# A change to a kernel

A Trainium2 kernel in raw Bass. Each change is traced through the code before it is run; then its result is given, and at the end why.

## The inputs

From the reference program:

~~~python
D_MODEL = 1024
BATCH = 1
SEQ = 512
DEPTH = 2
HEAD_DIM = 64
N_GROUP_HEADS = 4
GROUP_WIDTH = N_GROUP_HEADS * HEAD_DIM
MIX_WIDTH = 4 * GROUP_WIDTH
MLA_Q_RANK = 256
MLA_KV_RANK = 128
MLA_NOPE = 64
MLA_ROPE = 32
MLA_V = 64
SWA_KV_HEADS = 2
SWA_WINDOW = 128
IDX_HEADS = 8
IDX_DIM = 32
DSA_TOPK = 256
FOX_HEADS = 4
D_FF = 4 * D_MODEL
ROPE_THETA = 10000.0
Q_BLOCK = 128
EPS = 1e-6
IN_SPLITS = (
    MLA_Q_RANK, MLA_KV_RANK, MLA_ROPE,
    GROUP_WIDTH, SWA_KV_HEADS * HEAD_DIM, SWA_KV_HEADS * HEAD_DIM,
    GROUP_WIDTH, GROUP_WIDTH, GROUP_WIDTH, IDX_HEADS * IDX_DIM, IDX_DIM, IDX_HEADS,
    GROUP_WIDTH, GROUP_WIDTH, GROUP_WIDTH, FOX_HEADS,
)
IN_WIDTH = sum(IN_SPLITS)
DEPTH_2 = 1
DN_HEADS = 8
DN_DK = 128
DN_DV = 128
DN_QK_WIDTH = DN_HEADS * DN_DK
DN_WIDTH = DN_HEADS * DN_DV
CONV_K = 4
CHUNK = 64
DIL_CONFIGS = ((128, 1), (512, 4), (2048, 16))
HEADS_PER_GROUP = 4
ATTN_HEADS = HEADS_PER_GROUP * len(DIL_CONFIGS)
ATTN_HEAD_DIM = 64
def setup_inputs(seed=0):
    out = dict(first_inputs(seed))
    for name, value in second_inputs(seed + 1).items():
        if name != "x":
            out[name + "_2"] = value
    return out
def setup_inputs(seed=0):
    import zlib
    import numpy as np
    out = dict(_drawn_inputs(seed))
    spreads = {}
    factors = {'mla_q_norm': 8.0,
     'mla_kv_norm': 5.834,
     'swa_sinks': 8.0,
     'fox_b_f': 2.816,
     'norm_w_2': 6.739,
     'ada_b_2': 7.878,
     'a_log_2': 2.984,
     'dn_norm_w_2': 8.0,
     'final_norm_w_2': 2.79}
    for name, (base, spread) in spreads.items():
        noise = np.random.default_rng([zlib.crc32(name.encode()), seed]).standard_normal(out[name].shape)
        drawn = base * np.exp(spread * noise) if base else spread * noise
        out[name] = __import__('jax').numpy.asarray(drawn.astype(out[name].dtype))
    for name, factor in factors.items():
        out[name] = (out[name] * factor).astype(out[name].dtype)
    return out
~~~

## The kernel

This version passes the check below. Parts that the changes do not touch are left out, as marked.

~~~python
import itertools
from contextlib import ExitStack, contextmanager
import numpy as np
import concourse.bass as bass
from concourse import mybir
F32 = mybir.dt.float32
F32R = mybir.dt.float32r
BF16 = mybir.dt.bfloat16
ACT = mybir.ActivationFunctionType
ALU = mybir.AluOpType
AX_X = mybir.AxisListType.X
P = 128
S = 512
D = 1024
T = S // P
KD = D // P
# ... lines 17 to 61 left out
class WeightRing:
    def __init__(self, nc, ctx):
# ... lines 64 to 67 left out
        self.split = ctx.enter_context(nc.semaphore("weights_split"))
        self.items_done = ctx.enter_context(nc.semaphore("items_done"))
        self.restart([])
    def restart(self, items):
# ... lines 72 to 74 left out
    def send(self, sp, end):
        last = min(len(self.items), RING + (end - 1 + SPLIT_RING if end else 0))
        while self.sent < last:
            i = self.sent
            if i >= RING:
                sp.wait_ge(self.split, i - RING + 1)
# ... lines 81 to 92 left out
    def low(self, dve, using):
        while self.n_low < min(len(self.items), using + SPLIT_RING):
            i, n = self.n_low, self.size(self.n_low)
            dve.wait_ge(self.rounded, i + 1)
            dve.tensor_tensor(self.pairs[:, i % SPLIT_RING, 1, 0:n], self.buf[:, i % RING, 0:n],
                              self.pairs[:, i % SPLIT_RING, 0, 0:n].bitcast(F32), ALU.subtract).then_inc(self.split, 1)
            self.n_low += 1
    def take(self, pe):
        i = self.taken
        self.taken += 1
        pe.wait_ge(self.split, i + 1)
# ... lines 104 to 114 left out
def stage(nc, names):
    with ExitStack() as ctx:
        sems = [ctx.enter_context(nc.semaphore(n)) for n in names.split()]
# ... lines 118 to 127 left out
def spread(ap, axis, n):
    ap = ap.unsqueeze(axis)
    shape = list(ap.shape)
    shape[axis] = n
    return ap.broadcast_to(shape)
def rope_tables():
    half = 32
# ... lines 135 to 139 left out
    ident = sb("ident", [P, P])
# ... lines 141 to 176 left out
def norm_and_turn(nc, psum, x, xn, gains, pair, ident, small, bias=None, work=None):
    ss, ms, root, rstd = (small[:, 4 * i:4 * i + 4] for i in range(4))
    with stage(nc, "squared mean_ready root_ready dve_own scaled turned shifted high low") as (
            squared, mean_ready, root_ready, dve_own, scaled, turned, shifted, high, low), nc.Block() as block:
        @block.scalar
        def _(act):
# ... lines 183 to 186 left out
            for k in range(KD):
# ... lines 188 to 190 left out
                else:
                    act.wait_ge(shifted, k + 1)
                    act.activation(pair[:, k, 0, :], work[:, k % 2, :], ACT.Copy).then_inc(high, 1)
        @block.vector
        def _(dve):
            own = Chain(dve, dve_own)
            dve.wait_ge(squared, T)
            dve.tensor_scalar(ms, ss, 1.0 / D, EPS, ALU.mult, ALU.add).then_inc(mean_ready, 1)
# ... lines 199 to 202 left out
            def rest(k):
                dve.wait_ge(high, k + 1)
                if bias is None:
                    dve.scalar_tensor_tensor(out=pair[:, k, 1, :], in0=psum[:, k, :], scalar=gains[:, k:k + 1],
                                             in1=pair[:, k, 0, :].bitcast(F32), op0=ALU.mult,
                                             op1=ALU.subtract).then_inc(low, 1)
                else:
                    dve.tensor_tensor(pair[:, k, 1, :], work[:, k % 2, :], pair[:, k, 0, :].bitcast(F32),
                                      ALU.subtract).then_inc(low, 1)
            for k in range(KD):
# ... lines 213 to 218 left out
                dve.tensor_scalar(work[:, k % 2, :], psum[:, k, :], gains[:, k:k + 1], bias[:, k:k + 1],
                                  ALU.mult, ALU.add).then_inc(shifted, 1)
# ... lines 221 to 231 left out
def split_operand(nc, source, pair, n):
    with stage(nc, "high low") as (high, low), nc.Block() as block:
# ... lines 234 to 238 left out
        def _(dve):
            for k in range(n):
                dve.wait_ge(high, k + 1)
                dve.tensor_tensor(pair[:, k, 1, :], source(k), pair[:, k, 0, :].bitcast(F32),
                                  ALU.subtract).then_inc(low, 1)
# ... lines 244 to 247 left out
RUN = 8
TURN, VALUES, FINISH, FLIP, STORE = 2, 3, 7, 8, 9
def attention(nc, psum, jobs, stores, ident, ident_half, probs, probs_t, o_rows, stats, sems, besides=None):
    (scored, found, shifted, powered, turned, copied_act, copied_dve, valued, normed, flipped, stored, stored_low,
     dve_own, act_own, besides_done) = sems
# ... lines 253 to 259 left out
    with nc.Block() as block:
        @block.tensor
        def _(pe):
            def scores(p):
# ... lines 264 to 271 left out
                for j in pair:
                    first = jobs[j].width - jobs[j].mask.shape[1]
# ... lines 274 to 289 left out
            def values(p):
# ... lines 291 to 293 left out
                for j in (2 * p, 2 * p + 1):
# ... lines 295 to 300 left out
                    col = 64 * (j % RUN)
# ... lines 302 to 322 left out
        def _(dve):
# ... lines 324 to 343 left out
            def finish(run):
# ... lines 345 to 355 left out
                dve.tensor_tensor(by_job(o_rows[:, run % 2, :]), by_job(psum[:, OUT + run % 2, :]),
                                  spread(stats[:, 2, js], 2, 64), ALU.mult).then_inc(normed, 1)
            def store_low(run):
                dve.wait_ge(stored, run + 1)
                high, _, low = stores[run]
                dve.tensor_tensor(low, psum[:, OUT + run % 2, :], high.bitcast(F32), ALU.subtract).then_inc(stored_low, 1)
# ... lines 362 to 389 left out
        def _(act):
            own = Chain(act, act_own)
            def power(j):
# ... lines 393 to 398 left out
                act.activation(probs[:, j % PB, 0:job.width], psum[:, j % SB, 0:job.width], ACT.Exp,
                               bias=stats[:, 0, j:j + 1], scale=job.scale,
# ... lines 401 to 423 left out
def product_by_tokens(pe, psum, bank, weights, lhs, n_items, chunks, written=None):
# ... lines 425 to 450 left out
def rows(w, k0, kk, c0, c1):
# ... lines 452 to 457 left out
def output_products(nc, psum, x, weights, lhs, chunks, per_half, gate=None):
    start = weights.taken
    end = start + 2 * per_half
    with stage(nc, "summed gated") as (summed, gated), nc.Block() as block:
# ... lines 462 to 473 left out
        def _(dve):
            for c in range(2):
# ... lines 476 to 478 left out
                for t in range(T):
# ... lines 480 to 487 left out
                    dve.tensor_tensor(x[:, t, cols], prod, x[:, t, cols], ALU.add).then_inc(summed, 1)
def layers(nc, psum, x, weights, consts, norm1, w_in, mla_q_norm, mla_kv_norm, mla_w_uq, mla_w_ukv,
           swa_sinks, fox_b_f, w_out, norm2, w_up, w_down):
    ident, ones, causal, (ident_half, causal_half, window), gate_forms = consts
# ... lines 492 to 495 left out
    with nc.Fori(0, DEPTH) as l, ExitStack() as lay:
        def sb(name, shape, ctx=lay, dtype=F32):
            return ctx.enter_context(nc.sbuf_tensor(name, shape, dtype))
# ... lines 499 to 510 left out
        for half in range(2):
# ... lines 512 to 593 left out
def half_mlp(nc, psum, x, weights, turned_x, hidden, n, relu, square, per_half):
# ... lines 595 to 598 left out
    with stage(nc, "rectified squared high low summed") as (rectified, squared, high, low, summed), nc.Block() as block:
# ... lines 600 to 630 left out
        def _(dve):
            def rest(f):
                dve.wait_ge(high, f + 1)
                dve.tensor_tensor(hidden[:, f, 1, :], square[:, f % B, :], hidden[:, f, 0, :].bitcast(F32),
                                  ALU.subtract).then_inc(low, 1)
# ... lines 636 to 644 left out
            for c in range(2):
# ... lines 646 to 648 left out
                for t in range(T):
                    cols = slice(c * 512, (c + 1) * 512)
                    dve.tensor_tensor(x[:, t, cols], psum[:, 4 * c + t, :], x[:, t, cols], ALU.add).then_inc(summed, 1)
def rotate(dve, own, heads, tables, sines):
    n, half = heads.shape[1], heads.shape[3]
# ... lines 654 to 657 left out
    dve.tensor_tensor(heads[:, :, 0, :], heads[:, :, 0, :], sine[:, :, 1, :], ALU.subtract).then_inc(own.sem, 1)
# ... lines 659 to 729 left out
def latents(nc, psum, weights, proj, qa, ka, values, gates, gains, forget_bias, gate_forms, small, ident, rope,
# ... lines 731 to 745 left out
    with stage(nc, "squared mean_ready root_ready dve_own scaled turned gates_turned high low "
# ... lines 747 to 753 left out
        def _(act):
# ... lines 755 to 766 left out
            act.activation(gate_work[:, 1, :], gate_work[:, 1, :], ACT.Exp, scale=-1.0).then_inc(gate_exp, 1)
# ... lines 768 to 776 left out
        def _(dve):
            own = Chain(dve, dve_own)
            dve.wait_ge(squared, 2 * T)
            dve.tensor_scalar(ms[:, 0:4], ss[:, 0:4], 1.0 / QW, EPS, ALU.mult, ALU.add).then_inc(mean_ready, 1)
            dve.tensor_scalar(ms[:, 4:8], ss[:, 4:8], 1.0 / KW, EPS, ALU.mult, ALU.add).then_inc(mean_ready, 1)
# ... lines 782 to 788 left out
            for k in range(3):
                dve.wait_ge(high, k + 1)
                dve.scalar_tensor_tensor(out=latent_t[:, k, 1, :], in0=psum[:, k, :], scalar=gains[:, 16 + k:17 + k],
                                         in1=latent_t[:, k, 0, :].bitcast(F32), op0=ALU.mult,
                                         op1=ALU.subtract).then_inc(low, 1)
# ... lines 794 to 799 left out
            dve.tensor_scalar(gate_work[:, 1, :], gate_work[:, 1, :], 1.0, None, ALU.add).then_inc(gate_arg, 1)
# ... lines 801 to 820 left out
        def _(pool):
            def heads(ap, n):
                return ap.rearrange("p t (h c) -> p t h c", h=n)
            pool.tensor_copy(spread_f.rearrange("p t (h c) -> p t h c", h=4),
                             spread(values[:, :, f0:f0 + 4], 3, 32)).then_inc(repeated, 1)
            pool.tensor_copy(heads(ka[:], 4)[:, :, :, MLA_NOPE:MLA_DIM],
                             spread(proj[:, :, tok("kr"):tok("kr") + 32], 2, 4)).then_inc(repeated, 1)
# ... lines 828 to 832 left out
            pool.tensor_copy(heads(proj[:, :, 2 * P:3 * P], 4),
                             spread(proj[:, :, tok("ki"):tok("ki") + 32], 2, 4)).then_inc(repeated, 1)
        @block.tensor
        def _(pe):
# ... lines 837 to 848 left out
            pe.wait_ge(dve_own, 2)
# ... lines 850 to 857 left out
        for first, at in ((KI, 2 * P), (QI, tok("qi")), (CQ, tok("cq_")), (BK, 0), (BQ, tok("bq"))):
# ... lines 859 to 884 left out
def score_keys(nc, psum, values, turned, score, causal, relu):
# ... lines 886 to 889 left out
    with stage(nc, "scored rectified weighed") as (scored, rectified, weighed), nc.Block() as block:
# ... lines 891 to 907 left out
        def _(dve):
            for j, (t, h) in enumerate(todo):
# ... lines 910 to 912 left out
                dve.scalar_tensor_tensor(out=score[:, t, 0:w], in0=relu[:, j % B, 0:w],
                                         scalar=values[:, t, w0 + h:w0 + h + 1], in1=before, op0=ALU.mult,
                                         op1=ALU.add).then_inc(weighed, 1)
# ... lines 916 to 970 left out
H = 8
CONV = 4
CH = 128
N_CH = S // CH
# ... lines 975 to 977 left out
def norm_rows(nc, x, gain_row, work, small):
    gain, scaled_x = work[:, 0, :], work[:, 1:3, :]
    ss, ms, root, rstd = (small[:, 4 * i:4 * i + 4] for i in range(4))
    with stage(nc, "gain_landed squared mean_ready root_ready dve_own") as (
# ... lines 982 to 995 left out
        def _(dve):
            own = Chain(dve, dve_own)
            dve.wait_ge(squared, T)
            dve.tensor_scalar(ms, ss, 1.0 / D, EPS, ALU.mult, ALU.add).then_inc(mean_ready, 1)
# ... lines 1000 to 1005 left out
def second_constants(nc, decay_mask, level_masks, pick, window_incl, residues):
    with stage(nc, "filled masked") as (filled, masked), nc.Block() as block:
# ... lines 1008 to 1019 left out
        def _(pool):
# ... lines 1021 to 1026 left out
            for i, s in enumerate(LEVELS):
                half = level_masks[:, i, :].rearrange("p (j a w) -> p j a w", a=2, w=s)[:, :, 1, :]
# ... lines 1029 to 1034 left out
def modulation(nc, psum, weights, a, ident, ones, work, cols, conv_cols, modulated, gate_row, head_vecs, n_ada):
    vec_rows, conv_rows, silu_c, silu_pair, gate_bias, mod_rows = work
    n_cols = 41
    with stage(nc, "landed conv_landed bias_landed head_landed cleared turned dve_own silu_ready high low "
# ... lines 1039 to 1075 left out
        def _(act):
            act.wait_ge(dve_own, 2)
# ... lines 1078 to 1087 left out
        def _(dve):
# ... lines 1089 to 1094 left out
            for k in range(KD):
                dve.wait_ge(high, k + 1)
                dve.scalar_tensor_tensor(out=silu_pair[:, k, 1, :], in0=ones[:], scalar=silu_c[:, k:k + 1],
                                         in1=silu_pair[:, k, 0, :].bitcast(F32), op0=ALU.mult,
                                         op1=ALU.subtract).then_inc(low, 1)
# ... lines 1100 to 1110 left out
def conv_projection(nc, psum, weights, turned_x, parts, rows, conv_cols, pick, head_vecs, work, end, keep):
    before, squares, soft = work
# ... lines 1113 to 1118 left out
    with stage(nc, "copied convolved activated squared summed dve_own rows_exp rows_log "
# ... lines 1120 to 1148 left out
        def _(act):
# ... lines 1150 to 1165 left out
            act.activation(soft[:, 1, :], soft[:, 1, :], ACT.Exp, scale=-1.0).then_inc(rows_exp, 1)
            act.activation(head_vecs[:, 2:3], head_vecs[:, 0:1], ACT.Exp).then_inc(rows_exp, 1)
# ... lines 1168 to 1170 left out
            act.activation(rows[:, 0, :], psum[0:H, BETA, :], ACT.Sigmoid).then_inc(beta_ready, 1)
# ... lines 1172 to 1177 left out
        def _(dve):
            own = Chain(dve, dve_own)
            dve.memset(before[:, :, 0:3], 0.0).then_inc(zeroed, 1)
            weights.low(dve, start - 1)
            for c in range(CHUNKS):
# ... lines 1183 to 1187 left out
                for j in (1, 2):
                    own(dve.scalar_tensor_tensor(out=acc, in0=b[:, j:j + S], scalar=conv_cols[:, 24 * j + c:24 * j + c + 1],
                                                 in1=acc, op0=ALU.mult, op1=ALU.add))
                dve.scalar_tensor_tensor(out=b[:, 3:3 + S], in0=b[:, 3:3 + S],
                                         scalar=conv_cols[:, 72 + c:73 + c], in1=acc, op0=ALU.mult,
                                         op1=ALU.add).then_inc(convolved, 1)
                if c >= 1 and c - 1 < 2 * H:
                    square(dve, c - 1)
            own(dve.tensor_scalar(soft[:, 0, :], psum[0:H, DECAY, :], head_vecs[:, 1:2], None, ALU.add))
            dve.scalar_tensor_tensor(out=soft[:, 1, :], in0=soft[:, 0, :], scalar=-1.0, in1=soft[:, 0, :],
                                     op0=ALU.mult, op1=ALU.max).then_inc(a_ready, 1)
            dve.wait_ge(rows_exp, 2)
            dve.tensor_scalar(soft[:, 1, :], soft[:, 1, :], 1.0, None, ALU.add).then_inc(a_ready, 1)
            own(dve.tensor_scalar(head_vecs[:, 3:4], head_vecs[:, 2:3], -1.0, None, ALU.mult))
            dve.wait_ge(rows_log, 1)
            own(dve.scalar_tensor_tensor(out=soft[:, 0, :], in0=soft[:, 0, :], scalar=0.0, in1=soft[:, 1, :],
                                         op0=ALU.max, op1=ALU.add))
            own(dve.tensor_scalar(rows[:, 1, :], soft[:, 0, :], head_vecs[:, 3:4], None, ALU.mult))
def normalize_and_spread(nc, psum, parts, rows, ident, k_tok, v_tok, tok_cols, last_decay, work,
# ... lines 1207 to 1213 stand in the diff
                   "rows_turned") as (
            dve_own, q_done, root_ready, spread_done, scaled, k_turned, stored_act, stored_dve, rows_exp, lasts_ready,
            rows_turned), nc.Block() as block:
        @block.scalar
# ... lines 1218 to 1227 stand in the diff
                    h = i % H
                    out = (k_tok if i < H else v_tok)[:, :, h * P:(h + 1) * P]
                    act.activation(out, psum[:, i % 4, :].rearrange("p (t c) -> p t c", t=T), ACT.Copy
                                   ).then_inc(stored_act, 1)
        @block.vector
        def _(dve):
# ... lines 1234 to 1246 stand in the diff
                dve.wait_ge(spread_done, c + 1)
                if c < H:
                    dve.scalar_tensor_tensor(out=channels(c), in0=channels(c), scalar=float(P) ** -0.5,
                                             in1=psum[:, 4 + c % 3, :], op0=ALU.mult, op1=ALU.mult).then_inc(scaled, 1)
                else:
                    dve.tensor_tensor(channels(c), channels(c), psum[:, 4 + c % 3, :], ALU.mult).then_inc(scaled, 1)
            for i in range(16):
                dve.wait_ge(k_turned, i + 1)
                if i % 2 == 1:
                    h = i % H
# ... lines 1257 to 1268 stand in the diff
                pe.matmul(psum[:, 4 + c % 3, :], ident[0:16, c:c + 1].broadcast_to([16, P]), norms[:, 1, :], start=True,
                          stop=True).then_inc(spread_done, 1)
            for i in range(16):
                if i < H:
# ... lines 1273 to 1275 left out
                        pe.wait_ge(stored_act, (i - 4) // 2 + 1)
                    else:
                        pe.wait_ge(stored_dve, (i - 4) // 2 + 1)
                for t in range(T):
                    mm = pe.transpose(psum[:, i % 4, t * P:(t + 1) * P], channels(H + i)[:, t * P:(t + 1) * P], ident[:])
# ... lines 1281 to 1292 stand in the diff
        if name in programs:
            next(programs[name], None)
    for program in programs.values():
        for _ in program:
            pass
# ... lines 1298 to 1300 left out
def delta_order():
    lead = ("form dense form dense dense out dense dense base dense base dense base dense form dense base dense form "
            "dense out base dense dense base dense base dense base dense back dense dense dense dense dense").split()
    unit = "level dense base level dense level dense base level dense base level dense"
    period = (unit + " " + unit + " read dense read base dense products dense products dense").split()
    follow = "dense base back dense form dense form dense out".split()
# ... lines 1307 to 1314 left out
def delta(nc, psum, weights, turned_x, spilled, staging, q_t, k_t, k_tok, v_tok, rows, tok_cols, last_decay,
          decay_mask, level_masks, ident, work, scratch, n_dense):
    lt, attn, x_m, x_t, y, eg, lms, state, blocks, inverse, inverse_t, outer, beta = work
    beta_rows, block_rows, image_m, image_t = scratch
    dec, vb = y, eg
    G, HG = 2, 4
    N = T * G
    NH = H
    READ, OUT, ADDED, DENSE, SLOTS = 3, 4, 5, 6, 3
# ... lines 1324 to 1326 left out
    def heads(ap):
        return ap.rearrange("p (h c) -> p h c", h=HG)
    def column(hh):
        return slice(hh * P, (hh + 1) * P)
# ... lines 1331 to 1336 left out
    def updated(i):
        return HG * min(i, G * (T - 1))
    with stage(nc, "blank beta_out beta_in formed argued decayed exp_ready lower_ready attn_ready q_decayed blocks_out "
                   "blocks_in inverted inverse_turned images_out images_in level_ready y_done y_copied z_done x_refined "
                   "refined v_ready k_ready k_decayed solved stored dve_own read_state u_ready products o_stored "
                   "state_ready chunk_done evicted spilled_0 spilled_1 spilled_2") as (
            blank, beta_out, beta_in, formed, argued, decayed, exp_ready, lower_ready, attn_ready, q_decayed, blocks_out,
            blocks_in, inverted, inverse_turned, images_out, images_in, level_ready, y_done, y_copied, z_done, x_refined,
            refined, v_ready, k_ready, k_decayed, solved, stored, dve_own, read_state, u_ready, products, o_stored,
# ... lines 1346 to 1349 left out
        def _(sp):
            def out():
                for t in range(T):
                    if t == 0:
                        sp.dma_start(beta_rows[:], rows[:, 0, :]).then_inc(beta_out, 16)
# ... lines 1355 to 1363 left out
                    sp.wait_ge(lower_ready, G * (t + 1))
# ... lines 1365 to 1372 left out
            def back():
                for t in range(T):
# ... lines 1375 to 1385 left out
                    sp.wait_ge(solved, G * t)
                    sp.wait_ge(refined, 2 * G * t)
# ... lines 1388 to 1408 left out
        def _(pe):
            def form():
                for i in range(N):
                    t, g = i // G, i % G
                    tile = slice(t * P, (t + 1) * P)
                    if i:
                        pe.wait_ge(attn_ready, i)
                        pe.wait_ge(exp_ready, i)
                    if t >= 2 and g == 0:
                        pe.wait_ge(stored, G * (t - 1))
# ... lines 1419 to 1428 left out
            def level():
                for i in range(N):
# ... lines 1431 to 1433 left out
                    for lv in range(2):
                        j = 2 * i + lv
                        pe.wait_ge(level_ready, j + 1)
                        if lv == 0:
                            pe.wait_ge(images_in, 32 * (t + 1))
                            pe.wait_ge(attn_ready, formed_before)
                            pe.wait_ge(exp_ready, formed_before)
# ... lines 1441 to 1451 left out
                        for hh in range(HG):
# ... lines 1453 to 1455 left out
                            mm = pe.matmul(psum[:, 2, column(hh)], y[:, column(hh)], x_t[:, c], start=True, stop=True)
# ... lines 1457 to 1461 left out
                    scaled_k = lt[:, (i % 4) * HG * P:(i % 4 + 1) * HG * P]
                    for hh in range(HG):
                        c = slice(at + hh * P, at + (hh + 1) * P)
                        pe.matmul(psum[:, 0, column(hh)], x_t[:, c], vb[:, column(hh)], start=True, stop=True)
                        mm = pe.matmul(psum[:, 1, column(hh)], scaled_k[:, column(hh)], x_t[:, c], start=True, stop=True)
                    mm.then_inc(solved, 1)
                    yield
            def scan():
                def read(i):
                    t, g = i // G, i % G
                    tile = slice(t * P, (t + 1) * P)
# ... lines 1473 to 1476 left out
                    for hh in range(HG):
                        mm = pe.matmul(psum[:, READ, column(hh)], k_t[:, HG * g + hh, tile], state[:, HG * g + hh, :],
                                       start=True, stop=True)
                    mm.then_inc(read_state, 1)
                    for hh in range(HG):
                        pe.matmul(psum[:, OUT, column(hh)], q_t[:, HG * g + hh, tile], state[:, HG * g + hh, :],
                                  start=(hh == 0), stop=False, skip_group_check=True)
                def products_of(i):
                    t, g = i // G, i % G
# ... lines 1486 to 1494 left out
                    for hh in range(HG):
                        h = HG * g + hh
                        hc = slice(h * P, (h + 1) * P)
                        at = (i % 4) * HG * P + hh * P
                        mm = pe.matmul(psum[:, OUT, column(hh)], attn[:, at:at + P], v_tok[:, t, hc], start=(t == 0),
                                       stop=True, skip_group_check=True)
                    for hh in range(HG):
                        h = HG * g + hh
                        hc = slice(h * P, (h + 1) * P)
                        if t < T - 1:
                            mm = pe.matmul(psum[:, ADDED, column(hh)], k_tok[:, t, hc], v_tok[:, t, hc], start=True,
                                           stop=True)
                    mm.then_inc(products, 1)
                for i in range(N):
                    if i >= G:
# ... lines 1510 to 1529 left out
                                if kk % 2:
                                    yield
            woven(order, form=form(), level=level(), scan=scan(), dense=dense())
        @block.scalar
# ... lines 1534 to 1544 stand in the diff
                    for step in range(BASE_STEPS):
                        if step == BASE_STEPS - 1:
                            act.wait_ge(inverted, t + 1)
                            if t:
                                act.wait_ge(images_out, 32 + 2 * 16 * NB * t)
# ... lines 1550 to 1552 left out
            def level():
                for i in range(N):
                    t, g = i // G, i % G
                    for lv in range(2):
                        act.wait_ge(y_done, 2 * i + lv + 1)
                        for hh in range(HG):
                            h = HG * g + hh
                            copy = act.activation(y[:, column(hh)], psum[:, 0, column(hh)], ACT.Copy,
                                                  scale=tok_cols[:, 0, t, h:h + 1])
# ... lines 1562 to 1565 left out
                    tile = slice(t * P, (t + 1) * P)
                    act.activation(v_tok[:, t, HG * g * P:HG * (g + 1) * P], psum[:, 0, :], ACT.Copy)
                    act.activation(k_t[:, HG * g:HG * (g + 1), tile], heads(psum[:, 1, :]), ACT.Copy).then_inc(stored, 1)
                    yield
            def scan():
                for i in range(N):
                    t, g = i // G, i % G
                    yield
                    act.wait_ge(products, i + 1)
                    act.activation(v_tok[:, t, HG * g * P:HG * (g + 1) * P], psum[:, OUT, :],
# ... lines 1576 to 1597 left out
        def _(dve):
            own = Chain(dve, dve_own)
            dve.memset(x_m, 0.0).then_inc(blank, 1)
            dve.memset(x_t, 0.0).then_inc(blank, 1)
            def form():
                for i in range(N):
                    t, g = i // G, i % G
                    slot = slice((i % 4) * HG * P, (i % 4 + 1) * HG * P)
# ... lines 1606 to 1614 stand in the diff
                    dve.tensor_tensor(attn[:, slot], psum[:, 2, :], dec, ALU.mult).then_inc(attn_ready, 1)
                    yield
            def base():
                l, x = matrix(blocks), matrix(inverse)
                for t in range(T):
                    for step in range(BASE_STEPS):
                        if step == 0:
# ... lines 1622 to 1629 left out
                            own(dve.tensor_tensor(l, l, spread(beta[:, t, :], 1, SIZE), ALU.mult))
                        for j in range(4 * step, min(4 * step + 4, PIVOTS)):
                            below, left = SIZE - 1 - j, j + 1
                            part = outer[:, 0:below * left].rearrange("p (r c) -> p r c", r=below)
                            own(dve.tensor_tensor(part, spread(l[:, j, j + 1:SIZE], 2, left),
                                                  spread(x[:, j, 0:left], 1, below), ALU.mult))
                            step_done = dve.tensor_tensor(x[:, j + 1:SIZE, 0:left], x[:, j + 1:SIZE, 0:left], part,
                                                          ALU.subtract)
# ... lines 1638 to 1642 left out
            def level():
                for i in range(N):
                    at = slice(HG * P * (i % G), HG * P * (i % G + 1))
                    for lv in range(2):
                        yield
                        dve.wait_ge(z_done, 2 * i + lv + 1)
                        if lv == 0:
                            dve.tensor_tensor(x_m[:, at], x_m[:, at], psum[:, 1, :], ALU.subtract).then_inc(x_refined, 1)
                        dve.tensor_tensor(x_t[:, at], x_t[:, at], psum[:, 2, :], ALU.subtract).then_inc(refined, 1)
                        yield
                    yield
            def scan():
                for i in range(N):
                    t, g = i // G, i % G
                    c = slice(HG * P * g, HG * P * (g + 1))
                    if t:
                        dve.wait_ge(read_state, i - 1)
                        dve.tensor_tensor(v_tok[:, t, c], v_tok[:, t, c], psum[:, READ, :], ALU.subtract).then_inc(u_ready, 1)
                    yield
                    dve.wait_ge(products, i + 1)
                    for hh in range(HG):
                        h = HG * g + hh
                        added = psum[:, ADDED, column(hh)]
                        if t == T - 1:
                            continue
                        if t:
                            dve.scalar_tensor_tensor(out=state[:, h, :], in0=state[:, h, :],
                                                     scalar=last_decay[:, h, t:t + 1], in1=added, op0=ALU.mult,
                                                     op1=ALU.add).then_inc(state_ready, 1)
# ... lines 1672 to 1682 left out
        def _(pool):
            def decay_queries(i):
                t, g = i // G, i % G
                hs = slice(HG * g, HG * (g + 1))
                tile = slice(t * P, (t + 1) * P)
                pool.wait_ge(exp_ready, i + 1)
                pool.tensor_tensor(q_t[:, hs, tile], q_t[:, hs, tile], heads(eg), ALU.mult).then_inc(q_decayed, 1)
            def operands(i):
                t, g = i // G, i % G
                hs = slice(HG * g, HG * (g + 1))
                part = slice(HG * g * P, HG * (g + 1) * P)
# ... lines 1694 to 1702 left out
                pool.wait_ge(q_decayed, G * min(i // G + 2, T))
# ... lines 1704 to 1708 left out
                pool.tensor_tensor(heads(slot), kk, spread(tok_cols[:, 2, t, hs], 2, P), ALU.mult).then_inc(k_ready, 1)
                pool.wait_ge(k_ready, i + 1)
                pool.tensor_tensor(kk, kk, spread(tok_cols[:, 3, t, hs], 2, P), ALU.mult).then_inc(k_decayed, 1)
# ... lines 1712 to 1718 left out
def channel_products(nc, psum, weights, pair, chunks, epilogues, loads=None):
# ... lines 1720 to 1724 left out
    with stage(nc, "stored_act stored_dve dve_own loaded") as (stored_act, stored_dve, dve_own, loaded), nc.Block() as block:
# ... lines 1726 to 1742 left out
        def _(act):
            for c, e in enumerate(epilogues):
# ... lines 1745 to 1749 left out
        def _(dve):
            own = Chain(dve, dve_own)
            for c, e in enumerate(epilogues):
# ... lines 1753 to 1768 left out
def second_part(nc, psum, x, weights, consts, a):
    ident, ones, causal, (ident_half, causal_half, window), gate_forms = consts
    with ExitStack() as all2:
        def sb(name, shape, ctx=all2, dtype=F32):
            return ctx.enter_context(nc.sbuf_tensor(name, shape, dtype))
# ... lines 1774 to 1780 left out
        items.append(rows(win, 0, KD, COL_2["beta"], COL_2["beta"] + 16))
# ... lines 1782 to 1786 left out
        weights.restart(items + out_items)
# ... lines 1788 to 1797 left out
        with ExitStack() as ctx:
            norm_rows(nc, x, a["final_norm"].rearrange("(o d) -> o d", o=1), sb("norm_work", [P, 3, D], ctx), small)
            work = (sb("vec_rows_2", [64, P], ctx), sb("conv_rows", [96, P], ctx), sb("silu_c", [P, KD], ctx),
                    sb("silu_pair", [P, KD, 2, P], ctx, F32R), sb("gate_bias", [P, D], ctx),
                    sb("mod_rows", [P, 2 * D], ctx))
            modulation(nc, psum, weights, a, ident, ones, work, cols, conv_cols, modulated, gate_row, head_vecs, n_ada)
# ... lines 1804 to 1809 left out
        scratch = v_tok[:].rearrange("p t d -> p (t d)").rearrange("p (k s) -> p k s", k=H)
        with ExitStack() as conv:
            decay_mask = sb("decay_mask", [P, P], conv)
            level_masks = sb("level_masks", [P, len(LEVELS), P], conv)
            pick = sb("pick", [P, 31], conv)
# ... lines 1815 to 1822 stand in the diff
                              modulated[:, 0:8], turned_x, ident, small, bias=modulated[:, 8:16], work=scratch)
                with ExitStack() as c2:
                    conv_projection(nc, psum, weights, turned_x, (q_t, k_t, v_t), heads_rows, conv_cols, pick, head_vecs,
                                    (sb("before", [P, 3, S + 3], c2), scratch, sb("soft", [H, 2, S], c2)), n_conv,
                                    (x, x_kept))
# ... lines 1828 to 1834 stand in the diff
                        sb("inverse_cols", [P, D], ctx)[:], flat_v[:, 2560:3072], flat_v[:, 3072:3584],
                        (flat_v[:, 3584:4096], sb("lower_64", [P, 512], ctx)[:]),
                        flat_v[:, 1536:2560].rearrange("p (h c) -> p h c", h=H),
                        sb("blocks", [PROBLEMS + SIZE, SIZE * SIZE], ctx)[SIZE:],
                        sb("block_inverse", [PROBLEMS + SIZE, SIZE * SIZE], ctx)[SIZE:],
                        shared_rows[SIZE:].rearrange("p a s -> p (a s)"), sb("outer", [PROBLEMS + SIZE, 256], ctx)[SIZE:],
                        sb("block_beta", [PROBLEMS + SIZE, T, SIZE], ctx)[SIZE:])
                delta(nc, psum, weights, turned_x, spilled, v_t[:, 0:3, :], q_t, k_t, k_tok, v_tok, heads_rows, tok_cols,
                      last_decay, decay_mask, level_masks, ident, work,
# ... lines 1844 to 1868 left out
def gated_delta(nc, psum, o_tok, y_a, gate_a, y_pair, spilled, x, x_kept, cols, ident, o_stats):
    N_STATS = T * H
    junk = x
    with stage(nc, "z_landed gate_landed x_landed o_squared o_mean o_root o_scaled o_own z_ready gate_ready turned gated "
# ... lines 1873 to 1910 left out
        def _(dve):
            own = Chain(dve, o_own)
            dve.wait_ge(o_squared, N_STATS)
            dve.tensor_scalar(o_stats[:, 1, :], o_stats[:, 0, :], 1.0 / P, EPS, ALU.mult, ALU.add).then_inc(o_mean, 1)
            dve.wait_ge(o_root, 1)
            own(dve.reciprocal(o_stats[:, 3, :], o_stats[:, 2, :]))
            for t in range(T):
                o = o_tok[:, t, :].rearrange("p (h c) -> p h c", h=H)
                dve.tensor_tensor(o, o, spread(o_stats[:, 3, t * H:(t + 1) * H], 2, P), ALU.mult).then_inc(o_scaled, 1)
            def rest(h):
                dve.wait_ge(high, h + 1)
                dve.tensor_tensor(y_pair[:, h, 1, :], y_a[:, h, :], y_pair[:, h, 0, :].bitcast(F32),
                                  ALU.subtract).then_inc(low, 1)
# ... lines 1924 to 1931 left out
def dilated(nc, psum, weights, turned_x, free_chunks, merged, KB, window_incl, causal, residues, ident, ident_half,
# ... lines 1933 to 1980 left out
    with ExitStack() as c2:
# ... lines 1982 to 1984 left out
        with stage(nc, "logged z_ready turned dve_own powered spread_done weighed") as (
                logged, z_ready, turned, dve_own, powered, spread_done, weighed), nc.Block() as block:
            @block.scalar
            def _(act):
                act.activation(z, z, ACT.Silu).then_inc(z_ready, 1)
                act.activation(stats[:, 2, :], stats[:, 1, :], ACT.Ln).then_inc(logged, 1)
                act.wait_ge(dve_own, 3 + GROUPS + 2 + GROUPS)
                act.activation(lse[:], lse[:], ACT.Exp).then_inc(powered, 1)
# ... lines 1993 to 2021 left out
            def _(pe):
                pe.wait_ge(dve_own, 1)
                for g in range(GROUPS):
                    for b in range(T):
                        src = stats[:, 3, 16 * g + b:16 * g + b + 13:4]
# ... lines 2027 to 2035 left out
                pe.wait_ge(dve_own, 3 + GROUPS + 2 + GROUPS + 3 + GROUPS)
# ... lines 2037 to 2043 left out
def program(nc, a, out, first_only=False):
    with ExitStack() as ctx:
        def sb(name, shape, dtype=F32):
            return ctx.enter_context(nc.sbuf_tensor(name, shape, dtype))
        psum = ctx.enter_context(nc.psum_tensor("psum", [P, 8, 512], F32))
        x = sb("x_stream", [P, T, D])
# ... lines 2050 to 2084 left out
~~~

## The check

Each version is built for the chip and then run in the instruction-level simulator with its race detector on. The run must end, and the outputs must be finite and agree with the reference within bounds. A version can fail by a data race, a semaphore race, a deadlock, NaN or inf, wrong values, a read of memory that it has not written, or a refusal by the build. The simulator fills memory that was never written with NaN and refuses most reads of bytes that still belong to an earlier tile.

## Change 1, to the kernel above

~~~diff
--- before.py
+++ after.py
@@ -1207,7 +1207,8 @@
                          row_stats):
     SQ = 7
     norms, = row_stats
-    exps, lasts, restart = work
+    exps, lasts, restart, split = work
+    half = CH // 2
     def channels(c):
         return parts[c // H][:, c % H, :]
     with stage(nc, "dve_own q_done root_ready spread_done scaled k_turned stored_act stored_dve rows_exp lasts_ready "
@@ -1218,10 +1219,10 @@
         def _(act):
             act.wait_ge(q_done, 1)
             act.activation(norms[:, 0, :], norms[:, 0, :], ACT.Sqrt).then_inc(root_ready, 1)
-            act.wait_ge(lasts_ready, 1)
-            act.activation(exps[:, 0, :], rows[:, 1, :], ACT.Exp).then_inc(rows_exp, 1)
+            act.wait_ge(lasts_ready, 2)
+            act.activation(exps[:, 0, :], exps[:, 0, :], ACT.Exp).then_inc(rows_exp, 1)
             act.activation(exps[:, 1, :], exps[:, 1, :], ACT.Exp).then_inc(rows_exp, 1)
-            act.activation(lasts, lasts, ACT.Exp).then_inc(rows_exp, 1)
+            act.activation(lasts[:, 2 * T:3 * T], lasts[:, 2 * T:3 * T], ACT.Exp).then_inc(rows_exp, 1)
             for i in range(16):
                 act.wait_ge(k_turned, i + 1)
                 if i % 2 == 0:
@@ -1234,13 +1235,21 @@
             own = Chain(dve, dve_own)
             dve.tensor_scalar(norms[:, 0, :], psum[0:16, SQ, :], EPS, None, ALU.add).then_inc(q_done, 1)
             own(dve.memset(restart, 1.0))
-            own(dve.memset(restart.rearrange("p (n c) -> p n c", c=CH)[:, :, 0:1], 0.0))
+            own(dve.memset(restart.rearrange("p (n c) -> p n c", c=half)[:, :, 0:1], 0.0))
             own(dve.tensor_tensor_scan(exps[:, 0, :], restart, rows[:, 1, :], 0.0, ALU.mult, ALU.add))
             own(dve.tensor_copy(rows[:, 1, :], exps[:, 0, :]))
-            by_chunk = rows[:, 1, :].rearrange("p (n c) -> p n c", c=CH)
-            own(dve.tensor_copy(lasts.unsqueeze(2), by_chunk[:, :, CH - 1:CH]))
-            dve.tensor_tensor(exps[:, 1, :].rearrange("p (n c) -> p n c", c=CH),
-                              spread(lasts, 2, CH), by_chunk, ALU.subtract).then_inc(lasts_ready, 1)
+            own(dve.tensor_copy(split, exps[:, 0, :]))
+            own(dve.tensor_copy(lasts[:, 0:2 * T].unsqueeze(2),
+                                rows[:, 1, :].rearrange("p (n c) -> p n c", c=half)[:, :, half - 1:half]))
+            def part(ap, a):
+                return ap.rearrange("p (n a c) -> p n a c", a=2, c=half)[:, :, a, :]
+            first, second = lasts[:, 0:2 * T:2], lasts[:, 1:2 * T:2]
+            own(dve.tensor_tensor(part(split, 0), part(split, 0), spread(first, 2, half), ALU.subtract))
+            own(dve.tensor_tensor(part(exps[:, 0, :], 1), part(exps[:, 0, :], 1), spread(first, 2, half), ALU.add))
+            own(dve.tensor_copy(lasts[:, 3 * T:4 * T], first))
+            dve.tensor_tensor(lasts[:, 2 * T:3 * T], first, second, ALU.add).then_inc(lasts_ready, 1)
+            dve.tensor_tensor(exps[:, 1, :].rearrange("p (n c) -> p n c", c=CH), spread(second, 2, CH),
+                              split.rearrange("p (n c) -> p n c", c=CH), ALU.subtract).then_inc(lasts_ready, 1)
             dve.wait_ge(root_ready, 1)
             own(dve.reciprocal(norms[:, 1, :], norms[:, 0, :]))
             for c in range(2 * H):
@@ -1257,12 +1266,12 @@
                     out = (k_tok if i < H else v_tok)[:, :, h * P:(h + 1) * P]
                     dve.tensor_copy(out, psum[:, i % 4, :].rearrange("p (t c) -> p t c", t=T)).then_inc(stored_dve, 1)
             dve.wait_ge(rows_turned, 1)
-            own(dve.tensor_copy(tok_cols[:].rearrange("p a t h -> p (a t h)"), psum[:, 4, 0:4 * T * H]))
+            own(dve.tensor_copy(tok_cols[:].rearrange("p a t h -> p (a t h)"), psum[:, 4, 0:5 * T * H]))
             own(dve.tensor_tensor(tok_cols[:, 2], tok_cols[:, 2], tok_cols[:, 0], ALU.mult))
-            own(dve.tensor_copy(last_decay[:].rearrange("p h n -> p (h n)"), psum[:, 5, 0:H * N_CH]))
+            own(dve.tensor_copy(last_decay[:].rearrange("p h n -> p (h n)"), psum[:, 5, 0:H * 2 * T]))
         @block.tensor
         def _(pe):
-            pe.wait_ge(dve_own, 6)
+            pe.wait_ge(dve_own, 9)
             for c in range(2 * H):
                 if c >= 3:
                     pe.wait_ge(scaled, c - 2)
@@ -1281,12 +1290,13 @@
                 mm.then_inc(k_turned, 1)
             pe.wait_ge(scaled, 2 * H)
             pe.wait_ge(rows_exp, 3)
-            for i, src in enumerate((rows[:, 0, :], rows[:, 1, :], exps[:, 0, :], exps[:, 1, :])):
+            for i, src in enumerate((rows[:, 0, :], rows[:, 1, :], exps[:, 0, :], exps[:, 1, :], split)):
                 for t in range(T):
                     o = (i * T + t) * H
                     pe.transpose(psum[:, 4, o:o + H], src[:, t * P:(t + 1) * P], ident[0:H, 0:H])
             for h in range(H):
-                mm = pe.matmul(psum[:, 5, h * N_CH:(h + 1) * N_CH], ident[0:H, h:h + 1].broadcast_to([H, P]), lasts, start=True, stop=True)
+                mm = pe.matmul(psum[:, 5, h * 2 * T:(h + 1) * 2 * T], ident[0:H, h:h + 1].broadcast_to([H, P]),
+                               lasts[:, 2 * T:4 * T], start=True, stop=True)
             mm.then_inc(rows_turned, 1)
 def woven(order, **programs):
     for name in order:
@@ -1534,11 +1544,17 @@
         def _(act):
             def form():
                 for i in range(N):
+                    t, g = i // G, i % G
                     if i:
                         act.wait_ge(q_decayed, i)
                     act.wait_ge(argued, i + 1)
                     act.activation(dec, dec, ACT.Exp).then_inc(decayed, 1)
-                    act.activation(eg, psum[:, 0, :], ACT.Exp).then_inc(exp_ready, 1)
+                    act.activation(heads(eg)[:, :, 0:P // 2], heads(psum[:, 0, :])[:, :, 0:P // 2], ACT.Exp)
+                    for hh in range(HG):
+                        part = slice(hh * P + P // 2, (hh + 1) * P)
+                        growth = act.activation(eg[:, part], psum[:, 0, part], ACT.Exp,
+                                                bias=last_decay[:, HG * g + hh, T + t:T + t + 1])
+                    growth.then_inc(exp_ready, 1)
                     yield
             def base():
                 for t in range(T):
@@ -1606,9 +1622,12 @@
                     dve.wait_ge(formed, i + 1)
                     for hh in range(HG):
                         h = HG * g + hh
-                        arg = dve.scalar_tensor_tensor(out=dec[:, column(hh)], in0=psum[:, 0, column(hh)],
-                                                       scalar=tok_cols[:, 1, t, h:h + 1], in1=decay_mask[:],
-                                                       op0=ALU.subtract, op1=ALU.add)
+                        for a, col in ((0, 1), (1, 4)):
+                            part = slice(hh * P + a * P // 2, hh * P + (a + 1) * P // 2)
+                            arg = dve.scalar_tensor_tensor(out=dec[:, part], in0=psum[:, 0, part],
+                                                           scalar=tok_cols[:, col, t, h:h + 1],
+                                                           in1=decay_mask[:, a * P // 2:(a + 1) * P // 2],
+                                                           op0=ALU.subtract, op1=ALU.add)
                     arg.then_inc(argued, 1)
                     dve.wait_ge(decayed, i + 1)
                     dve.tensor_tensor(lt[:, slot], psum[:, 1, :], dec, ALU.mult).then_inc(lower_ready, 1)
@@ -1815,8 +1834,8 @@
             second_constants(nc, decay_mask, level_masks, pick, window_incl, residues)
             shared_rows = sb("heads_rows", [PROBLEMS + SIZE, 2, S], conv)
             heads_rows = shared_rows[0:H]
-            tok_cols = sb("tok_cols", [P, 4, T, H], conv)
-            last_decay = sb("last_decay", [P, H, N_CH], conv)
+            tok_cols = sb("tok_cols", [P, 5, T, H], conv)
+            last_decay = sb("last_decay", [P, H, 2 * T], conv)
             with ExitStack() as ctx:
                 v_t = sb("v_t", [P, H, S], ctx)
                 norm_and_turn(nc, psum, x, v_t[:].rearrange("p k s -> p (k s)").rearrange("p (t c) -> p t c", t=T),
@@ -1828,7 +1847,7 @@
                 k_tok = sb("k_tok", [P, T, D], ctx)
                 normalize_and_spread(nc, psum, (q_t, k_t, v_t), heads_rows, ident, k_tok, v_tok, tok_cols,
                                      last_decay, (x[0:H, 0, :].rearrange("p (a s) -> p a s", a=2),
-                                                  x[0:H, 2, 0:N_CH], x[0:H, 1, 0:S]),
+                                                  x[0:H, 2, 0:4 * T], x[0:H, 1, 0:S], x[0:H, 1, S:2 * S]),
                                      (x[0:16, 3, :].rearrange("p (a s) -> p a s", a=2),))
                 flat_x, flat_v = (b[:].rearrange("p a c -> p (a c)") for b in (x, v_t))
                 work = (flat_x[:, 0:2048], flat_x[:, 2048:4096], sb("inverse_rows", [P, D], ctx)[:],
~~~

### Trace

1. The diff, in order.
- `normalize_and_spread` setup: `work` gains `split`; `half = CH // 2` is 64.
- Scalar block: waits for `lasts_ready` 2 instead of 1, exponentiates `exps[:, 0, :]` in place, and exponentiates only `lasts[:, 8:12]`.
- Vector block: the scan restarts every 64 columns. New writes go to `split`, both halves of the sums, and four groups of `lasts`. `lasts_ready` now rises twice.
- Vector tail: bank 4 is copied out over 160 columns, bank 5 over 64.
- Tensor block: `pe.wait_ge(dve_own, 6)` becomes 9.
- Tensor tail: a fifth source `split` goes to bank 4; bank 5 takes `lasts[:, 8:16]`, eight columns per head.
- `delta`, scalar `form`: `eg` is written by one activation on the first halves and four biased ones on the second halves.
- `delta`, vector `form`: `dec` is made in halves, with `tok_cols` column 1 or 4.
- `second_part`: `tok_cols` [P, 5, T, H], `last_decay` [P, H, 8], `lasts` 16 columns, and `split` at `x[0:H, 1, 512:1024]`.

2. The arithmetic of the sums. Take one chunk of 128 columns. After the scan, `exps[:, 0]` and `rows[:, 1]` hold the sum L within each half. `lasts[:, 0:8]` takes column 63 of each of the 8 halves, so `first` (step 2 from 0) and `second` (step 2 from 1) hold 4 values each. `split` becomes L - first in half 0 and L in half 1, which is the sum relative to the middle. `exps[:, 0]` becomes L in half 0 and L + first in half 1, the full sum. `exps[:, 1]` = second - split, which is the total minus the full sum in both halves. `lasts[:, 8:12]` is the total and `lasts[:, 12:16]` is `first`, not exponentiated. All agree with what the old names held.

3. Storage. `x` rows are 1024 wide. `exps` fills row 0, `restart` row 1 columns 0 to 511, `split` row 1 columns 512 to 1023, `lasts` row 2 columns 0 to 15, and `norms` row 3. Do any of them overlap? No: each has its own row or half row. The shapes pair as [H, 4, 64] against `spread(first, 2, half)`, and [H, 4, 128] against `spread(second, 2, CH)`. Each half view starts at partition 0, so the operands start in one quadrant.

4. Ordering for the scalar reads. The `exps[:, 0]` add goes through `own` before either `lasts_ready` increment. The total is written with the first increment and `exps[:, 1]` with the second. `act.wait_ge(lasts_ready, 2)` covers all three inputs. The in-place exponential of `exps[:, 0]` needs no remaining vector reader: `rows`, `split` and `lasts` copied from it or from `rows` earlier. This closes.

5. The count behind `pe.wait_ge(dve_own, ...)`. The Tensor block's first matmul is `pe.matmul(psum[:, 4 + c % 3, :], ident[...], norms[:, 1, :], ...)`. Its moving operand is written by `own(dve.reciprocal(norms[:, 1, :], norms[:, 0, :]))`. Which increment is that?
Old list of `own` calls: memset 1, memset 2, scan 3, copy to `rows` 4, copy to `lasts` 5, reciprocal 6. The old wait of 6 is exactly the reciprocal.
New list: memset 1, memset 2, scan 3, copy to `rows` 4, copy to `split` 5, copy to `lasts[:, 0:8]` 6, subtract in `split` 7, add in `exps[:, 0]` 8, copy to `lasts[:, 12:16]` 9, reciprocal 10.
The two plain `tensor_tensor` calls carry `lasts_ready` and do not count, and the opening `tensor_scalar` carries `q_done`. So 9 is the copy to `lasts[:, 12:16]`, one short of the reciprocal.

6. Does the body of `Chain`, left out, alter this? The passing kernel's wait of 6 matches one increment per `own` call, with the reciprocal sixth. Four calls were added, so the reciprocal's value is 10 whatever the wait inside the chain looks like.

7. Does anything else hold the first matmul? In the Tensor loop the only other wait is `if c >= 3: pe.wait_ge(scaled, c - 2)`. For c = 0, 1, 2 it does not apply. For c = 3 it waits for `scaled` 1, which the Vector engine issues after the reciprocal, so later trips are ordered. `root_ready` is waited on by the Vector engine only. The hunk ends at that wait and the matmul is the next line, so no hidden wait stands between.

8. The window. When `dve_own` reaches 9, the Vector engine still has two `tensor_tensor` instructions to run, then `dve.wait_ge(root_ready, 1)`, then the reciprocal. The Tensor engine can start reading `norms[:, 1, :]` at once. The engines are independent processors that meet only at semaphores, as the Trainium skill says in its architecture overview. The read of c = 0 and the reciprocal's write of the same bytes, `x[0:16, 3, 512:1024]`, are therefore unordered, and the likely timing reads before the write.

9. What would the stale bytes be? They are in `x`, the residual stream's buffer, which earlier phases have written; it is not fresh memory. So the early read is not one of never-written bytes. The products would be wrong but finite, and the race detector sees the unordered pair first. No increment becomes ambiguous: `dve_own` rises on one engine only, so this is not a semaphore race.

10. Tail of the same stage. `pe.wait_ge(rows_exp, 3)` follows all three exponentials, which follow `lasts_ready` 2, so `split` and `lasts` are final. Bank 4 holds 5 * 4 * 8 = 160 columns, offset `(i * T + t) * H` up to 152 plus 8. Bank 5 holds 8 * 8 = 64. Both fit 512. Bank 4 was last used at c = 15 (4 + 0), and `pe.wait_ge(scaled, 2 * H)` releases it.

11. `delta`. Column 4 of `tok_cols` is `split`; for second-half columns, `psum[:, 0]` relative to the middle minus `split` gives the full difference. For first-half columns, column 1 is right for first-half rows; second-half rows lie later in the chunk and depend on `decay_mask`, whose fill lines are left out. The bias `last_decay[:, h, T + t]` is the raw `first`, matching index 4 + t of eight. The last of four activations carries `exp_ready`, and ScalarE's queue is strict FIFO. Who writes `psum[:, 0]` is in left-out lines; it presumably spreads `rows[:, 1]`. `last_decay[:, h, t:t + 1]` still reads the exponentiated total.

12. Space. `tok_cols` grows by 128 bytes and `last_decay` by 128 bytes per partition, which is small.

13. Weighing. The sums, layouts and scalar waits close. The Tensor engine's wait is one short: 9 where the reciprocal is the tenth `own` increment. The missing order exists on every schedule, at c = 0 of the first spreading matmul, before any output could be compared. The forecast is a data race on `norms[:, 1, :]` between the Vector engine's write and the Tensor engine's read; wrong values would follow only behind it.

Verdict before the run: it fails with a data race (chance of passing: 3 in 100).

### Result

The version failed with a data race.

~~~text
RaceCondition: Single-core race (core 0)
READ(x_stream) without proper synchronization with prior op WRITE(x_stream) which is DVE instruction #1480, but this READ is only synchronized with DVE instructions through #1477.
Prior Instruction I-9135 : DVE Reciprocal wait:S[root_ready]>=1 out=[dt.float32@x_stream_set+3584:[[4096, 16], [1, 512]]] in=[dt.float32@x_stream_set+3072:[[4096, 16], [1, 512]]]  update:S[dve_own]++1
Current Instruction I-9203 :  PE Matmult wait:S[dve_own]>=9 out=[dt.float32@psum_set+2048:[[4096, 128], [1, 512]]] in=[dt.float32@x_stream_set+3584:[[4096, 16], [1, 512]], dt.float32@ident_set:[[128, 16], [0, 128]]] start_tensor_calc=True stop_tensor_calc=True tile_size=(32, 128) tile_position=(0, 0)  update:S[spread_done]++1
~~~

## Trying a fix

Step 5 found it: the Reciprocal, DVE #1480, is the tenth `own` increment, while the Matmult waits for `dve_own` 9, reached at #1477. The repair makes that wait count the reciprocal's own increment; no other printed wait uses this stage's `dve_own`.

~~~diff
--- before.py
+++ after.py
@@ -1272,5 +1272,5 @@
         @block.tensor
         def _(pe):
-            pe.wait_ge(dve_own, 9)
+            pe.wait_ge(dve_own, 10)
             for c in range(2 * H):
                 if c >= 3:
~~~

With 10 the first matmul starts only after `norms[:, 1, :]` is written. The value is reachable without the Tensor engine: the reciprocal needs only `root_ready`, which ScalarE raises after `q_done`, so no new deadlock arises. The remaining risk is a second fault behind the first, in the split decay of `delta`, whose values rest partly on left-out lines such as the fill of `decay_mask`. The printed shapes and counts there agree, so a pass is likely. Chance of passing: 90 in 100.

The patched version passed the check.

The pass confirms that waiting for 10 orders the first spreading matmul behind the reciprocal, and that the split decay in `delta` agrees with the reference within bounds; the patched version was not run on a chip. The patch cures the fault and adds no more order than that read needs. It keeps the whole change, giving up only the early start that made the race. No printed line shows a second place to mend.

## Why change 1 failed

The rule is in the Trainium skill's architecture overview: engines run in parallel and are ordered only by semaphores, and unsynchronised access to one memory is a real hazard. Before the change, the wait for 6 named the reciprocal, then the sixth `own` call. The change put four calls ahead of it and raised the wait by three. On a chip, the early matmul could read the old bytes of `x` and spread wrong norms (not run).

The trace in hindsight. The forecast was right, and by the real cause. Step 5 decided it; steps 6 and 7 closed off a different count and any other protection for c = 0, 1 and 2.

Step 2 is false in "All agree with what the old names held": `rows[:, 1, :]` held sums over 128 columns and now restarts every 64. Step 11 uses the new meaning correctly.

Step 11 rested on left-out lines for the writer of `psum[:, 0]` ("presumably") and for `decay_mask`. The pass of the patched version settles these doubts in the simulator. Step 9's wrong finite values were not observed. No second fault showed.

To carry over. When a change inserts or removes calls that raise a counted semaphore ahead of a producer, recount the producer's value from the first call and compare it with each absolute wait on that semaphore that guards a use of the producer's output, even where the diff has already raised that wait.
